# A change to a kernel

A Trainium2 kernel in raw Bass. Each change is traced through the code before it is run; then its result is given, and at the end why.

## The inputs

From the reference program:

~~~python
D_MODEL = 1024
BATCH = 1
SEQ = 512
DEPTH = 2
DEC_BATCH = 1
DEC_SEQ = 32
PAST_LEN = 1024
CHUNK = 64
Q_BLOCK = 128
N_MEM = 256
EPS = 1e-6
NEG_BIG = -1e30
EXP_CLIP = 80.0
FOX_HEADS = 8
FOX_DIM = 64
FOX_BIAS_INIT = 2.0
MLA_HEADS = 4
MLA_Q_RANK = 384
MLA_KV_RANK = 256
MLA_NOPE = 128
MLA_ROPE = 64
MLA_V = 128
ROPE_THETA = 10000.0
HG_HEADS = 4
HG_DK = 128
HG_DV = 128
X_HEADS = 4
X_DIM = 128
D_FF = 4 * D_MODEL
N_BRANCH = 3
BRANCH_W = 512
IN_SIZES = (FOX_HEADS * FOX_DIM, FOX_HEADS * FOX_DIM, FOX_HEADS * FOX_DIM, FOX_HEADS,
            MLA_Q_RANK, MLA_KV_RANK, MLA_ROPE,
            HG_HEADS * HG_DK, HG_HEADS * HG_DK, HG_HEADS * HG_DV, HG_HEADS * HG_DV,
            D_MODEL, D_MODEL, D_MODEL)
D_IN = sum(IN_SIZES)
kernel_name = 'hybrid_streaming_encoder_step'
~~~

The reference program's inputs, by name, type and shape:

~~~text
x_prompt: float32 [1, 512, 1024]
x_sample: float32 [1, 32, 1024]
cache_fox_k: float32 [2, 1, 1024, 8, 64]
cache_fox_v: float32 [2, 1, 1024, 8, 64]
cache_fox_logf: float32 [2, 1, 1024, 8]
cache_mla_ckv: float32 [2, 1, 1024, 256]
cache_mla_kpe: float32 [2, 1, 1024, 64]
state_hgrn: float32 [2, 1, 4, 128, 128]
cache_mem_k: float32 [2, 1, 256, 4, 128]
cache_mem_v: float32 [2, 1, 256, 4, 128]
mem_prompt: float32 [1, 256, 1024]
w_in: float32 [2, 1024, 7368]
b_fox: float32 [2, 8]
g_mla_q: float32 [2, 384]
w_mla_uq: float32 [2, 384, 768]
g_mla_kv: float32 [2, 256]
w_mla_ukv: float32 [2, 256, 1024]
g_hgrn_out: float32 [2, 128]
lb_hgrn: float32 [2, 512]
w_branch: float32 [2, 3, 512, 1024]
w_out: float32 [2, 1024, 1024]
w_xq: float32 [2, 1024, 512]
w_mem_k: float32 [2, 1024, 512]
w_mem_v: float32 [2, 1024, 512]
w_xo: float32 [2, 512, 1024]
w_up: float32 [2, 1024, 4096]
w_down: float32 [2, 4096, 1024]
g_norm: float32 [2, 6, 1024]
~~~

## The kernel

This version passes the check below. Parts that the changes do not touch are left out, as marked.

~~~python
from contextlib import ExitStack
import numpy as np
import concourse.bass as bass
from concourse import mybir
F32 = mybir.dt.float32
F32R = mybir.dt.float32r
U8 = mybir.dt.uint8
ALU = mybir.AluOpType
ACT = mybir.ActivationFunctionType
AX = mybir.AxisListType
P = 128
D_MODEL, SEQ, DEPTH, DEC_SEQ, PAST_LEN = 1024, 512, 2, 32, 1024
CHUNK, N_MEM, EPS, NEG_BIG, EXP_CLIP = 64, 256, 1e-6, -1e30, 80.0
FOX_HEADS, FOX_DIM = 8, 64
# ... lines 15 to 20 left out
NT = SEQ + DEC_SEQ
HALF = NT // 2
TB = SEQ // P
# ... lines 24 to 28 left out
CACHED = PAST_LEN + DEC_SEQ
RAW, SPLIT = 4, 2
MLP_GROUPS = D_FF // D_MODEL
C_FQ, C_FK, C_FV, C_FF = 0, 512, 1024, 1536
C_CQ = C_FF + FOX_HEADS
# ... lines 34 to 38 left out
K_ID, K_ONES, K_CAUSAL, K_CHUNK, K_SAMPLE, K_ROT = 0, 128, 256, 384, 512, 544
K_COS, K_SIN, K_RESET, K_SEL = 672, 672 + NT, 672 + 2 * NT, 672 + 3 * NT
K_HEAD = K_SEL + 256
K_END = K_HEAD + FOX_HEADS
V_NORM, V_CQ, V_CKV, V_HG, V_LB, V_ROWS = 0, 48, 51, 53, 54, 62
LEVELS = [64, 32, 16, 8, 4, 2, 1]
NL = len(LEVELS) + 1
LOW_ROWS = 32
BIG, SMALL = 2.0 ** 60, 2.0 ** -60
assert PAST_LEN % CHUNK == 0 and DEC_SEQ <= CHUNK
class Turns:
    def __init__(self):
        self.fills, self.uses, self.of = {}, {}, {}
    def add(self, bank, name, parts=1):
        assert name not in self.of, name
        fills, uses = self.fills.get(bank, 0), self.uses.get(bank, 0)
        self.fills[bank], self.uses[bank] = fills + parts, uses + 1
        self.of[name] = (bank, fills, uses, parts)
def weight_slots():
    s = []
    def w_in(col, n, name):
        s.extend(("w_in", 0, KT, col + P * i, P, [(name, i)]) for i in range(n))
    def branch(b):
        for j in range(KT // 2):
# ... lines 63 to 69 stand in the diff
    branch(1)
    w_in(C_HF, 4, "hf"), w_in(C_HG, 4, "hg"), w_in(C_HQ, 4, "hq"), w_in(C_HI, 4, "hi")
    branch(2)
    s.extend(("w_out", 0, KT, P * n, P, [("out", n)]) for n in range(KT))
    s.extend(("w_mem_k", 0, KT, P * n, P, [("memk", n)]) for n in range(4))
    s.extend(("w_mem_v", 0, KT, P * n, P, [("memv", n)]) for n in range(4))
    s.extend(("w_xq", 0, KT, P * n, P, [("xq", n)]) for n in range(4))
    s.extend(("w_xo", 0, 4, 256 * j, 256, [("xo", 2 * j), ("xo", 2 * j + 1)]) for j in range(4))
    for g in range(1):
        s.extend(("w_up", 0, KT, P * n, P, [("up", n)]) for n in range(KT))
        s.extend(("w_down", 0, KT, P * n, P, [("down", n)]) for n in range(KT))
    return s
SLOTS = weight_slots()
SLOT_OF = {name: n for n, s in enumerate(SLOTS) for name in s[5]}
MLP0 = SLOT_OF["up", 0]
MLP_N = 2 * KT
HG_STEP_U, HG_STEP_O = 0, 2
PREPARED = {
    "fox": {8 + 6 * j: ("foxs", 0, "KT", j) for j in range(4)},
    "mla": dict(zip((2, 4, 6, 8, 10, 12, 14, 16, 17), [("mlas", "ckvT", j) for j in range(4)] +
                    [("mlas", "kpeT", j) for j in range(2)] + [("mlas", "wukT", j) for j in range(2)] +
                    [("mlas", "qabs")])),
    "x": {4: ("xs", "KT", 0), 8: ("xs", "KT", 1)},
}
def prompt_units(heads, causal):
    return [(qb, h) for qb in range(TB) for h in range(heads)]
def plan_layer():
    t = Turns()
    count = {"g": 0, "t": 0}
    def gemm(*names):
        for n in names:
            t.add(f"G{count['g'] % 2}", n)
            count["g"] += 1
# ... lines 103 to 107 left out
    def tokens(kind):
        for tb in range(TB + 1):
            tr((kind, "tok", tb))
    def attention(kind, heads):
        n = TB * heads
        for i in range(n + 2):
            if i < n:
                t.add(f"A{i % 2}", (kind, "S", i))
            if 1 <= i <= n:
                gemm((kind, "PT", i - 1))
            if i >= 2 and (i - 2) % heads == 0:
                t.add("O", (kind, "O", (i - 2) // heads), heads)
            if i in PREPARED[kind]:
                t.add("T", PREPARED[kind][i])
    def sample(kind, banks=("A0", "A1", "T"), batches=3):
        for b in banks:
            t.add(b, (kind, "S", b))
        for j in range(batches):
            tr((kind, "PT", j))
        t.add("A0", (kind, "PV"))
    def to_features(kind):
        for f in range(4):
            tr((kind, "feat", f))
    def branch(b):
        for j in range(KT // 2):
# ... lines 133 to 144 stand in the diff
            t.add(b, (("foxs", g), "S", b))
        if g == 0:
            gemm(*[("foxs", 1, "KT", j) for j in range(4)])
        for j in range(3):
            tr((("foxs", g), "PT", j))
        t.add("A0", (("foxs", g), "PV"))
    to_features("fox")
    branch(0)
    gemm(*[("cq", n) for n in range(QT)])
    gemm(*[("ckv", n) for n in range(MT)], ("kpe", 0))
    stat(1), stat(2)
    t.add("A0", ("rot", 0, 0)), t.add("A1", ("rot", 0, 1))
    gemm(*[("qn", h) for h in range(4)], ("qpe", 0), ("qpe", 1))
    for j in (1, 2):
        t.add("A0", ("rot", j, 0)), t.add("A1", ("rot", j, 1))
    tokens("ckv")
    for h in range(4):
        gemm(("kn", h))
    for tb in range(TB):
        gemm(("vm", tb))
    attention("mla", MLA_HEADS)
    sample("mlas")
    t.add("A1", ("mlas", "o"))
    to_features("mla")
    branch(1)
    gemm(*[(k, n) for k in ("hf", "hg", "hq", "hi") for n in range(4)])
    tokens("hi")
# ... lines 172 to 220 left out
def hybrid_encoder(nc, A, O):
    with ExitStack() as ctx:
# ... lines 223 to 236 left out
        h_hi, h_lo = sb("h_hi", [P, KT, NT], F32R), sb("h_lo", [P, KT, NT], F32R)
# ... lines 238 to 253 left out
        M = alternatives(
            4 * RW,
            [("U", [P, KT, NT], F32)],
            [("fk_s", [DEC_SEQ, 512], F32), ("fo_tok", [P, TB, 512], F32), ("ncums", [FOX_HEADS, CACHED], F32),
             ("ncum_parts", [P, SEQ], F32R)])
        m_area = sb("m_area", [P, RW])
        R = alternatives(
# ... lines 261 to 264 left out
            [("fvT", [P, 4, NT], F32)],
# ... lines 266 to 270 left out
            [("hgap0", [P, 2176], F32), ("ho_tok", [P, TB, 512], F32), ("hsq", [P, HG_DIM], F32),
             ("hST", [P, TB, P], F32), ("hS0", [P, HG_HEADS, P], F32),
             ("hSf", [P, HG_HEADS, P], F32), ("hAT", [P, 2, TB, P], F32),
             ("hATs", [DEC_SEQ, 2, DEC_SEQ], F32), ("hkd", [P, NT], F32), ("hkdT", [P, TB, P], F32), ("hkdTs", [DEC_SEQ, P], F32),
# ... lines 275 to 279 left out
        S = alternatives(
            None,
            [("x_tok", [P, TB, D_MODEL], F32), ("xs_tok", [DEC_SEQ, D_MODEL], F32)],
            [("fq", [P, FOX_HEADS, NT], F32), ("fk", [P, 4, NT], F32), ("fv_tok", [P, TB, 512], F32),
             ("fv_s", [DEC_SEQ, 512], F32), ("fk_tok", [P, TB, 512], F32),
             ("foS", [P, 4, DEC_SEQ], F32), ("fq_new", [P, FOX_HEADS, DEC_SEQ], F32),
             ("flogT", [FOX_HEADS, NT], F32), ("flogf", [P, TB + 1, FOX_HEADS], F32), ("clogf", [P, CB, FOX_HEADS], F32)],
            [("ckv", [P, MT, NT], F32), ("wukv", [P, MT, 1024], F32),
             ("qn", [P, 4, NT], F32), ("qpe", [P, 2, NT], F32), ("kn", [P, 4, SEQ], F32),
             ("vm", [P, TB, 512], F32), ("ckv_s", [DEC_SEQ, 512], F32), ("moS", [P, 4, DEC_SEQ], F32),
# ... lines 290 to 297 left out
            [("hq", [P, 4, NT], F32), ("hf", [P, 4, NT], F32), ("hk", [P, 4, NT], F32), ("hg", [P, 4, NT], F32),
             ("hv", [P, TB, 512], F32), ("hv_s", [DEC_SEQ, 512], F32), ("ho_s", [DEC_SEQ, 512], F32),
             ("hE", [P, 2, NT], F32)],
            [("xq", [P, 4, NT], F32), ("mkT", [P, 4, N_MEM], F32), ("mvT", [P, 4, N_MEM], F32),
             ("mk_tok", [P, MB, 512], F32), ("mv_tok", [P, MB, 512], F32), ("xo_tok", [P, TB, 512], F32),
             ("xoS", [P, 4, DEC_SEQ], F32), ("xsK", [P, MB, 512], F32), ("xsV", [P, MB, 512], F32),
# ... lines 304 to 313 left out
        SCORES = psum[:, 4:7, :].rearrange("p a b -> p (a b)")
# ... lines 315 to 333 left out
        DMA = {n: sem("dma_" + n) for n in (
            "vecs", "state", "foxc", "wuq", "wukv", "mlac", "mem", "xsc", "clogf",
            "k_out", "v_out", "ckv_out", "mem_out", "out", "y_out")}
# ... lines 337 to 343 left out
        def filled(eng, name, part=None, t=plan, plus=0):
            bank, fills, _, parts = t.of[name]
            eng.wait_ge(FILLED[bank], fills + (parts if part is None else part) + plus)
        def emptied(eng, name, t=plan, plus=0):
            bank, _, uses, _ = t.of[name]
            eng.wait_ge(EMPTIED[bank], uses + 1 + plus)
# ... lines 350 to 360 left out
        def empty_sem(name, t=plan):
            return EMPTIED[t.of[name][0]]
        def both(tile):
            return tile.rearrange("p (a n) -> p a n", a=2)
        def g_tile(name, rows=P):
            return bank_of(name)[0:rows, :, 0:HALF]
# ... lines 367 to 380 left out
        SCALE = {"fox": 1.0, "mla": (MLA_NOPE + MLA_ROPE) ** -0.5, "x": X_DIM ** -0.5}
        SCALE[("foxs", 0)] = SCALE[("foxs", 1)] = 1.0
        SCALE["mlas"], SCALE["xs"] = SCALE["mla"], SCALE["x"]
        O_TOK = {"fox": M["fo_tok"], "mla": S["mo_tok"], "x": S["xo_tok"], "hg": R["ho_tok"]}
        O_S = {"fox": S["foS"], "mla": S["moS"], "x": S["xoS"]}
        r_hi, r_lo, U = R["r_hi"], R["r_lo"], M["U"]
# ... lines 387 to 391 left out
        def source(l, matrix, row, kt, col, cols):
            if matrix.startswith("w_branch"):
                w = A["w_branch"][bass.ds(l, 1), int(matrix[-1])]
            else:
                w = A["w_in" if matrix == "kpe" else matrix][bass.ds(l, 1)]
            w = w.rearrange("a r c -> (a r) c")
            return w[row if not isinstance(row, int) else slice(row, row + P * kt), col:col + cols] \
# ... lines 399 to 457 left out
        def level_view(tile, lv):
            w = 2 * LEVELS[lv]
            return tile[:, 0:SEQ if w > DEC_SEQ else NT].rearrange("p (b w) -> p b w", w=w)
# ... lines 461 to 484 left out
        def gemm(pe, name, hi, lo, cols=(0, NT), plus_s=0, plus_t=0, wait_h=None, kts=None, wait_r=None):
            s = SLOT_OF[name]
            _, _, kt, _, ccols, results = SLOTS[s]
            c = P * results.index(name)
            G = bank_free(pe, name, plus=plus_t)
            if c == 0:
                pe.wait_ge(weights_split, s + 1 + plus_s)
            whi = w_hi[:, s % SPLIT, :].rearrange("p (k c) -> p k c", k=kt)[:, :, c:c + P]
            wlo = w_lo[:, s % SPLIT, :].rearrange("p (k c) -> p k c", k=kt)[:, :, c:c + P]
            n = cols[1] - cols[0]
            parts = [(0, HALF), (HALF, NT)] if n == NT else [cols]
            order = [(k, a) for a in range(len(parts)) for k in range(kt)]
            if wait_h is not None or wait_r is not None:
                order = [(k, a) for k in range(kt) for a in range(len(parts))]
            for k, a in order:
                c0, c1 = parts[a]
                if a == 0 and wait_h is not None:
                    pe.wait_ge(h_lo_ready, wait_h + k + 1)
                if a == 0 and wait_r is not None:
                    pe.wait_ge(r_lo_ready, wait_r + (k + 1))
                dst = G[:, a, 0:c1 - c0]
                pe.matmul(dst, whi[:, k, :], hi[:, k, c0:c1], start=k == 0, stop=False)
                pe.matmul(dst, whi[:, k, :], lo[:, k, c0:c1], start=False, stop=False)
                last = pe.matmul(dst, wlo[:, k, :], hi[:, k, c0:c1], start=False, stop=k == kt - 1)
            last.then_inc(fill_sem(name), 1)
# ... lines 510 to 521 left out
        def tokens(pe, kind, tiles):
            for tb in range(TB + 1):
                c0, c1 = (P * tb, P * tb + P) if tb < TB else (SEQ, NT)
                bank = bank_free(pe, (kind, "tok", tb))
                at = 0
                for tile in tiles:
                    rows = tile.shape[0]
                    last = pe.transpose(bank[0:c1 - c0, at:at + rows], tile[:, c0:c1], ident[0:rows, 0:rows])
                    at += rows
                last.then_inc(fill_sem((kind, "tok", tb)), 1)
# ... lines 532 to 537 left out
                    scores(pe, qb, h, dst).then_inc(fill_sem((kind, "S", i)), 1)
# ... lines 539 to 561 left out
                bank = bank_free(pe, (kind, "PT", j))
                for tile, at in blocks:
                    cols = tile.shape[1]
                    last = pe.transpose(bank[0:cols, at:at + P], tile, ident)
                last.then_inc(fill_sem((kind, "PT", j)), 1)
            emptied(pe, (kind, "PT", (n_keys - 1) // 512))
        def to_features(pe, kind):
            emptied(pe, (kind, "O", TB - 1))
            for f in range(4):
                transposes(pe, (kind, "feat", f),
                           [(O_TOK[kind][:, tb, P * f:P * f + P], P * tb) for tb in range(TB)])
        def branch(pe, b):
            for n in range(0, KT, 2):
                gemm(pe, ("gate", b, n), h_hi, h_lo)
                gemm(pe, ("gate", b, n + 1), h_hi, h_lo)
                if n == 0 and b < 2:
                    emptied(pe, (("fox", "mla")[b], "feat", 3))
                elif n == 0:
                    pe.wait_ge(r_lo_ready, 4)
                gemm(pe, ("br", b, n), r_hi, r_lo)
                gemm(pe, ("br", b, n + 1), r_hi, r_lo)
        def fox_cached_v(g):
            return R["fVc"] if g == 0 else S["fk_tok"][:, :, :].rearrange("p a (b c) -> p (a b) c", b=2)
        def chunks(name_banks):
# ... lines 586 to 602 stand in the diff
                name = ("flogf", tb)
                pe.matmul(bank_free(pe, name)[0:c1 - c0, 0:FOX_HEADS], S["flogT"][:, c0:c1],
                          ident[0:FOX_HEADS, 0:FOX_HEADS], start=True, stop=True).then_inc(fill_sem(name), 1)
            pe.wait_ge(DMA["clogf"], 16)
            for j in range(2):
                name = ("clogf", j)
                bank = bank_free(pe, name)
                for b in range(4):
# ... lines 611 to 616 stand in the diff
                n = dst.shape[1]
                pe.matmul(dst, head_rows[:, h:h + 1].to_broadcast([P, P]), M["ncum_parts"][:, 0:n],
                          start=True, stop=True)
                return pe.matmul(dst, fq[:, h, P * qb:P * qb + P], fk[:, h // 2, 0:n],
                                 start=False, stop=True, skip_group_check=True)
            def cached_keys(name):
                _, g, _, j = name
                f, half = j // 2, j % 2
                if j == 0:
                    pe.wait_ge(DMA["foxc"], 48 + 16 * g)
                transposes(pe, name, [(R["fKc"][:, 4 * half + b, P * f:P * f + P], P * b) for b in range(4)])
            attention(pe, "fox", scores, lambda b, h: S["fv_tok"][:, b, 64 * h:64 * h + 64], FOX_DIM, cached_keys)
            for g in range(2):
                kind = ("foxs", g)
                for j in (2, 3):
                    emptied(pe, ("foxs", g, "KT", j))
                for bank, c0, c1 in chunks(("A0", "A1", "T")):
                    dst = bank_free(pe, (kind, "S", bank))
                    pe.matmul(dst[:, 0:c1 - c0], SEL[:, P * g:P * g + P], M["ncums"][:, c0:c1],
                              start=True, stop=True)
                    for f in range(2):
                        k = R["fKT"][:, f, c0:c1] if c0 < PAST_LEN else fk[:, 2 * g + f, SEQ:NT]
                        q = S["fq_new"][:, :, :].rearrange("p h n -> p (h n)")
                        q = q[:, 64 * (2 * g + f):64 * (2 * g + f) + 64]
                        last = pe.matmul(dst[64 * f:64 * f + 64, 0:c1 - c0], q, k,
                                         start=False, stop=True, skip_group_check=True)
                    last.then_inc(fill_sem((kind, "S", bank)), 1)
# ... lines 644 to 649 left out
                for f in range(2):
# ... lines 651 to 655 left out
                    last = pe.matmul(out, S["fv_s"][:, c:c + P], PTs[0:DEC_SEQ, CB, 64 * f:64 * f + 64],
# ... lines 657 to 665 left out
        def pe_mla(pe):
            ckv, kpe, wukv, qn, qpe = S["ckv"], R["kpe"], S["wukv"], S["qn"], S["qpe"]
            cq, kn, vm = S["cq"], S["kn"], S["vm"]
            for n in range(QT):
                gemm(pe, ("cq", n), h_hi, h_lo)
            for n in range(MT):
                gemm(pe, ("ckv", n), h_hi, h_lo)
            gemm(pe, ("kpe", 0), h_hi, h_lo)
# ... lines 674 to 679 left out
            for n in range(6):
                name = ("qn", n) if n < 4 else ("qpe", n - 4)
                G = bank_free(pe, name)
# ... lines 683 to 694 left out
            tokens(pe, "ckv", [ckv[:, 0, :], ckv[:, 1, :], kpe[0:MLA_ROPE, :]])
            pe.wait_ge(DMA["wukv"], 16)
            for h in range(4):
                G = bank_free(pe, ("kn", h))
# ... lines 699 to 702 left out
            for tb in range(TB):
                G = bank_free(pe, ("vm", tb))
# ... lines 705 to 750 left out
            for c in range(MT):
# ... lines 752 to 754 left out
                last = pe.matmul(dst[:, P * c:P * c + P], S["ckv_s"][:, P * c:P * c + P],
                                 S["msPT"][0:DEC_SEQ, CB, :], start=False, stop=True)
# ... lines 757 to 766 left out
        def pe_hgrn(pe):
            hq, lc, hk = S["hq"], S["hf"], S["hk"]
            for kind in ("hf", "hg", "hq", "hi"):
                for n in range(4):
                    gemm(pe, (kind, n), h_hi, h_lo)
            emptied(pe, ("hi", 3)), emptied(pe, ("hi", 2))
            tokens(pe, "hi", [R["hviT"][:, n, :] for n in range(4)])
            emptied(pe, ("hi", "tok", TB)), emptied(pe, ("hi", "tok", TB - 1))
            def products(h, lv):
                name = ("hgA", h, lv)
                G = bank_free(pe, name)
# ... lines 778 to 787 left out
                if diagonal or LEVELS[lv] < DEC_SEQ:
                    last = pe.matmul(G[0:DEC_SEQ, 1, 0:DEC_SEQ], k[:, SEQ:NT], q[:, SEQ:NT], start=True, stop=True)
# ... lines 790 to 800 left out
            def outputs(h):
# ... lines 802 to 815 left out
                pe.matmul(dst[0:DEC_SEQ, 0:P], R["hATs"][:, h % 2, :], S["hv_s"][:, P * h:P * h + P],
                          start=True, stop=False)
                pe.matmul(dst[0:DEC_SEQ, 0:P], R["hqd"][:, SEQ:NT], R["hS0"][:, h, :], start=False, stop=True) \
# ... lines 819 to 838 left out
        def pe_layer(pe):
# ... lines 840 to 851 left out
            for n in range(KT):
                if n % (KT // 2) == 0:
                    memory_transposes(4 * n // KT), memory_transposes(4 * n // KT + 1)
                gemm(pe, ("out", n), h_hi, h_lo, wait_h=KT if n == 0 else None)
# ... lines 856 to 863 left out
            gemm(pe, ("xq", 0), h_hi, h_lo, wait_h=2 * KT)
# ... lines 865 to 868 left out
            for n in range(1, 4):
                gemm(pe, ("xq", n), h_hi, h_lo)
# ... lines 871 to 901 left out
            with pe.Fori(0, MLP_GROUPS) as g:
                for n in range(KT):
                    gemm(pe, ("up", n), h_hi, h_lo, plus_s=g * MLP_N, plus_t=g * (MLP_N // 2),
# ... lines 905 to 909 left out
        def act_code():
            n = [0]
            def chain(ins):
                ins.then_inc(scalar_chain, 1)
                n[0] += 1
# ... lines 915 to 919 left out
            def rs_of(act, k, features):
                for a in range(2):
                    name = ("stat", k, a)
                    filled(act, name)
                    nc.scalar.activation(acc[:, a * HALF:(a + 1) * HALF], bank_of(name)[:, 0:HALF], ACT.Ln,
                                         bias=eps[:, 0:1], scale=1.0 / features).then_inc(empty_sem(name), 1)
                emptied(act, ("stat", k, 1)), emptied(act, ("stat", k, 0))
                exp(rs, acc, scale=-0.5).then_inc(rs_ready, 1)
            def h_high(act, base, tiles=range(KT)):
                for t in tiles:
                    act.wait_ge(h32_ready, base + t + 1)
                    copy(h_hi[:, t, :], sq[:, t, :]).then_inc(h_hi_ready, 1)
            def evacuate(act, name, out):
                filled(act, name)
                copy(out, g_tile(name, out.shape[0])).then_inc(empty_sem(name), 1)
            def square_and_keep(act, name, sq_tile, keep):
                filled(act, name)
                nc.scalar.activation(both(sq_tile), g_tile(name), ACT.Square).then_inc(square_ready, 1)
                copy(both(keep), g_tile(name)).then_inc(empty_sem(name), 1)
# ... lines 939 to 954 left out
            def attention(act, kind):
                units = prompt_units(HEADS[kind], kind != "x")
                for i in range(len(units) + 3):
                    if i < len(units):
# ... lines 959 to 962 left out
                        exp(eg[:, i % 2, 0:nk], bank_of((kind, "S", i))[:, 0:nk], bias=negmax[:, i:i + 1],
                            scale=SCALE[kind], accum_out=rsum[:, i:i + 1]).then_inc(empty_sem((kind, "S", i)), 1)
# ... lines 965 to 975 left out
            def sample(act, kind, n_keys, o_out, prepared=()):
                Ps, PTs = SBUF_P[kind]
                act.wait_ge(row_max, RMAX[kind] + 1)
                for j, c0 in enumerate(range(0, n_keys, 512)):
                    c1 = min(c0 + 512, n_keys)
                    name = (kind, "S", ("A0", "A1", "T")[j])
                    exp(Ps[:, c0:c1], SCORES[:, c0:c1], bias=negmax[:, 63:64], scale=SCALE[kind],
# ... lines 983 to 985 left out
                for j, c0 in enumerate(range(0, n_keys, 512)):
# ... lines 987 to 992 left out
                    else:
                        copy(PTs[0:DEC_SEQ, 4 * j, :], bank_of(name)[0:DEC_SEQ, 0:P]).then_inc(empty_sem(name), 1)
                name = (kind, "PV")
                filled(act, name)
                if kind[0] == "foxs":
                    pv = bank_of(name)[:, 0:P].rearrange("p (f j n) -> p f j n", f=2, j=2)
                    chain(copy(o_out[0:64], pv[0:64, :, 0, :]))
# ... lines 1000 to 1009 left out
                    copy(r_hi[:, f, 0:SEQ], bank_of(name)).then_inc(o_hi_ready, 1)
            def gates(act, b):
                for m in range(KT):
                    filled(act, ("gate", b, m))
                    if m >= 2:
                        emptied(act, ("br", b, m - 2))
                    exp(both(eg[:, m % 2, :]), g_tile(("gate", b, m)), scale=-1.0) \
                        .then_inc(empty_sem(("gate", b, m)), 1)
            def store(act, name, l, prompt, sample, key="out"):
                if prompt is not None:
                    dst = O["p_" + name][bass.ds(l, 1), 0]
                    dst = dst.rearrange("a s h d -> (a s) (h d)") if len(dst.shape) == 4 else \
                        dst.rearrange("a s c -> (a s) c")
                    act.dma_start(dst.rearrange("(b p) c -> p b c", p=P), prompt).then_inc(DMA[key], 16)
                if sample is not None:
                    dst = O["s_" + name][bass.ds(l, 1), 0]
                    dst = dst.rearrange("a s h d -> (a s) (h d)") if len(dst.shape) == 4 else \
                        dst.rearrange("a s c -> (a s) c")
                    act.dma_start(dst, sample).then_inc(DMA[key], 16)
            def act_lb(act):
                act.wait_ge(hz_vector, 1)
                exp(small[:, 8:16], small[:, 0:8]).then_inc(hz_scalar, 1)
            def cached(name, l, c0, c1):
                src = layer_of(name, l)[:, 0]
                src = src.rearrange("a s h d -> (a s) (h d)") if len(src.shape) == 4 else \
# ... lines 1035 to 1051 stand in the diff
                nc.scalar.activation(both(S["flogT"][:, :]), g_tile(name, FOX_HEADS), ACT.Identity,
                                     bias=bfox[:, 0:1]).then_inc(empty_sem(name), 1)
                act.wait_ge(ff_vector, 1)
                chain(exp(eg[0:FOX_HEADS, 0, :], eg[0:FOX_HEADS, 0, :], scale=-1.0))
# ... lines 1056 to 1061 stand in the diff
                store(act, "fox_v", l, S["fv_tok"][:, :, :], S["fv_s"][:, :], "v_out")
                load(act, R["fKc"][:, :, :], cached("cache_fox_k", l, 0, 256), "foxc")
# ... lines 1064 to 1071 stand in the diff
                    sample(act, ("foxs", g), CACHED, S["foS"][:, 2 * g:2 * g + 2, :],
                           [("foxs", 1, "KT", j) for j in range(4)] if g == 0 else [])
                emptied(act, (("foxs", 1), "PV"))
                o_high(act, "fox")
                emptied(act, ("fox", "feat", 3))
                act.wait_ge(DMA["v_out"], 64)
                for k in range(QT):
                    uq = layer_of("w_mla_uq", l).rearrange("a r (h c) -> (a r) h c", h=4)[P * k:P * k + P]
                    load(act, S["wuqn"][:, k, :, :], uq[:, :, 0:MLA_NOPE], "wuq")
                    load(act, S["wuqp"][:, k, :, :], uq[:, :, MLA_NOPE:], "wuq")
                load(act, S["wukv"][:, :, :], layer_of("w_mla_ukv", l).rearrange("a r c -> (a r) c")
                     .rearrange("(k p) c -> p k c", p=P), "wukv")
                gates(act, 0)
            def act_mla(act, l):
                for m in range(QT):
                    square_and_keep(act, ("cq", m), S["msq"][:, m, :], S["cq"][:, m, :])
                act.wait_ge(square_sum_ready, 2)
                for m in range(MT):
                    square_and_keep(act, ("ckv", m), S["msq"][:, m, :], S["ckv"][:, m, :])
                emptied(act, ("br", 0, KT - 1))
                emptied(act, ("br", 0, KT - 2))
                evacuate(act, ("kpe", 0), both(R["kpe"][:, :]))
                load(act, R["ckvc"][:, :, :], cached("cache_mla_ckv", l, 0, 256), "mlac")
                kp = R["kpec"][:, :, :].rearrange("p b (t c) -> p b t c", t=2)
# ... lines 1096 to 1099 left out
                for m in range(6):
                    name = ("qn", m) if m < 4 else ("qpe", m - 4)
                    evacuate(act, name, both(S["qn"][:, m, :] if m < 4 else S["qpe"][:, m - 4, :]))
# ... lines 1103 to 1108 left out
                store(act, "mla_ckv", l, o[:, :, 0:256], S["ckv_s"][:, 0:256], "ckv_out")
                store(act, "mla_kpe", l, o[:, :, 256:320], S["ckv_s"][:, 256:320], "ckv_out")
# ... lines 1111 to 1119 left out
            def act_hgrn(act, l):
# ... lines 1121 to 1123 left out
                for m in range(4):
                    evacuate(act, ("hf", m), both(hf[:, m, :]))
                def other(kind, m):
                    if kind == "hq":
                        evacuate(act, ("hq", m), both(S["hq"][:, m, :]))
                    elif kind == "hi":
                        if m == 0:
                            emptied(act, ("br", 1, KT - 1)), emptied(act, ("br", 1, KT - 2))
                        evacuate(act, ("hi", m), both(R["hviT"][:, m, :]))
                    else:
                        filled(act, ("hg", m))
                        exp(both(S["hg"][:, m, :]), g_tile(("hg", m)), scale=-1.0).then_inc(empty_sem(("hg", m)), 1)
                others = [(kind, m) for kind in ("hg", "hq", "hi") for m in range(4)]
                ta, tb_, tc, td, te = eg[:, 0, :], eg[:, 1, :], acc, rs, hE[:, 0, :]
                for h in range(HG_HEADS):
                    act.wait_ge(hz_vector, 2 + 3 * h)
                    chain(exp(ta, ta, scale=-1.0))
                    wait_chain(act)
                    chain(nc.scalar.activation(tb_, ta, ACT.Ln, bias=1.0))
# ... lines 1143 to 1145 left out
                    chain(nc.scalar.activation(tc, tc, ACT.Ln))
                    chain(nc.scalar.activation(td, td, ACT.Ln))
                    exp(hk[:, h, :], te, scale=-1.0).then_inc(hz_scalar, 1)
# ... lines 1149 to 1152 left out
                def keep_kd(h):
# ... lines 1154 to 1159 left out
                    copy(R["hkdTs"][:, :], bank_of(name)[0:DEC_SEQ, 0:P]).then_inc(empty_sem(name), 1)
                def keep_outputs(h):
                    prompt, new = ("hg", "O", h), ("hg", "Os", h)
                    filled(act, prompt), filled(act, new)
                    blocks = [(bank_of(prompt)[:, P * tb:P * tb + P], P) for tb in range(TB)] + \
                        [(bank_of(new)[0:DEC_SEQ, 0:P], DEC_SEQ)]
                    for tb, (o, rows) in enumerate(blocks):
                        chain(nc.scalar.activation(R["hsq"][0:rows, :], o, ACT.Square,
                                                   accum_out=small[0:rows, tb:tb + 1]))
                        wait_chain(act)
                    for rows, c0, c1 in ((P, 0, TB), (DEC_SEQ, TB, TB + 1)):
                        rms = small[0:rows, c0:c1]
                        chain(nc.scalar.activation(rms, rms, ACT.Ln, bias=eps[0:rows, 0:1], scale=1.0 / HG_DIM))
                    wait_chain(act)
                    for rows, c0, c1 in ((P, 0, TB), (DEC_SEQ, TB, TB + 1)):
                        chain(exp(small[0:rows, c0:c1], small[0:rows, c0:c1], scale=-0.5))
                    wait_chain(act)
                    for tb, (o, rows) in enumerate(blocks):
                        out = R["ho_tok"][:, tb, P * h:P * h + P] if tb < TB else S["ho_s"][:, P * h:P * h + P]
                        ins = nc.scalar.activation(out, o, ACT.Copy, scale=small[0:rows, tb:tb + 1])
                        if tb < TB - 1:
                            chain(ins)
                        else:
                            ins.then_inc(empty_sem(prompt if tb < TB else new), 1)
                for h in range(HG_HEADS):
                    for lv, half in enumerate(LEVELS):
                        i = h * len(LEVELS) + lv
                        n_tok = SEQ if 2 * half > DEC_SEQ else NT
                        e = hE[:, i % 2, 0:n_tok].rearrange("p (b w) -> p b w", w=2 * half)
                        act.wait_ge(hl_diff, i + 1)
                        chain(exp(e[:, :, half:], e[:, :, half:]))
                        exp(e[:, :, 0:half], e[:, :, 0:half], scale=-1.0).then_inc(hl_exp, 1)
# ... lines 1192 to 1195 left out
                        if lv == 5:
                            act.wait_ge(hd_diff, h + 1)
                            chain(exp(R["hqd"][:, :], hf[:, h, :]))
                            chain(exp(R["hkd"][:, :], R["hkd"][:, :], scale=-1.0))
                            lcp = hf[:, h, 0:SEQ].rearrange("p (b w) -> p b w", w=P)
                            chain(exp(small[:, 16:16 + TB], lcp[:, :, P - 1]))
# ... lines 1202 to 1218 left out
            def act_cross(act, l):
                filled(act, ("gate", 2, KT - 1)), filled(act, ("br", 2, KT - 1))
                for m in range(KT):
                    emptied(act, ("br", 2, m))
                    copy(h_hi[:, m, :], U[:, m, :]).then_inc(h_hi_ready, 1)
# ... lines 1224 to 1248 left out
                for kind, tile in (("mem_k", S["mk_tok"]), ("mem_v", S["mv_tok"])):
                    emptied(act, (kind.replace("_", ""), "tok", 1)), emptied(act, (kind.replace("_", ""), "tok", 0))
                    store(act, kind, l, tile[:, :, :], None, "mem_out")
                for m in range(4):
                    evacuate(act, ("xq", m), both(S["xq"][:, m, :]))
# ... lines 1254 to 1269 left out
            def act_mlp(act):
                with act.Fori(0, MLP_GROUPS) as g:
                    plus = g * (MLP_N // 2)
                    for m in range(KT):
# ... lines 1274 to 1279 left out
                        nc.scalar.activation(both(S["t1"][:, m % 2, :]), g_tile(name), ACT.Relu) \
# ... lines 1281 to 1304 left out
        def dve_code():
            n = [0]
            V = nc.vector
            def step(v, ins):
                n[0] += 1
                ins.then_inc(vector_chain, 1)
                v.wait_ge(vector_chain, n[0])
            def square_sum(v, k, tiles):
                base = SQ0[k]
                for t in range(1, NORMS[k]):
                    v.wait_ge(square_ready, base + t + 1)
                    first = tiles[:, 0, :] if t == 1 else acc
                    ins = V.tensor_tensor(acc, first, tiles[:, t, :], ALU.add)
                    if t < NORMS[k] - 1:
                        step(v, ins)
                    else:
                        ins.then_inc(square_sum_ready, 1)
            def low(v, t, base, src):
                v.wait_ge(h_hi_ready, base + t + 1)
                V.tensor_tensor(h_lo[:, t, :], src[:, t, :], h_hi[:, t, :].bitcast(F32), ALU.subtract) \
# ... lines 1325 to 1335 left out
            def to_tokens(v, kind, prompt, sample, cols):
                for tb in range(TB + 1):
                    name = (kind, "tok", tb)
                    filled(v, name)
                    dst = prompt[:, tb, 0:cols] if tb < TB else sample[:, 0:cols]
                    V.tensor_copy(dst, bank_of(name)[0:dst.shape[0], 0:cols]).then_inc(empty_sem(name), 1)
            def attention(v, kind, mask, dv):
# ... lines 1343 to 1353 left out
                for i, (qb, h) in enumerate(units):
# ... lines 1355 to 1360 left out
                    ins = V.tensor_reduce(negmax[:, i:i + 1], bank[:, 0:nk], AX.X, ALU.max, negate=True)
                    if SCALE[kind] != 1.0:
                        step(v, ins)
                        ins = V.tensor_scalar_mul(negmax[:, i:i + 1], negmax[:, i:i + 1], SCALE[kind])
                    ins.then_inc(row_max, 1)
# ... lines 1366 to 1368 left out
            def sample(v, kind, n_keys, masked):
# ... lines 1370 to 1372 left out
                if masked:
                    new = SCORES[:, PAST_LEN:CACHED]
                    step(v, V.tensor_tensor(new, new, cst[:, K_SAMPLE:K_SAMPLE + DEC_SEQ], ALU.add))
                ins = V.tensor_reduce(negmax[:, 63:64], SCORES[:, 0:n_keys], AX.X, ALU.max, negate=True)
                if SCALE[kind] != 1.0:
                    step(v, ins)
                    ins = V.tensor_scalar_mul(negmax[:, 63:64], negmax[:, 63:64], SCALE[kind])
                ins.then_inc(row_max, 1)
# ... lines 1381 to 1395 left out
            def merge(v, b):
                for m in range(KT):
# ... lines 1398 to 1402 left out
                    filled(v, name)
                    if b == 0:
                        V.tensor_tensor(both(U[:, m, :]), g_tile(name), both(e), ALU.mult).then_inc(empty_sem(name), 1)
                    else:
                        step(v, V.tensor_tensor(both(e), g_tile(name), both(e), ALU.mult))
                        V.tensor_tensor(U[:, m, :], U[:, m, :], e, ALU.add).then_inc(empty_sem(name), 1)
            def vectors(v):
                name = ("vec",)
                filled(v, name)
                V.tensor_copy(gT[:, 0:V_ROWS], bank_of(name)[:, 0:V_ROWS]).then_inc(empty_sem(name), 1)
                emptied(v, name)
            def lower_bound(v):
                l0, l1 = gT[:, V_LB:V_LB + 4], gT[:, V_LB + 4:V_LB + 8]
                step(v, V.tensor_tensor(small[:, 16:20], l0, l1, ALU.max))
                step(v, V.tensor_tensor(small[:, 0:4], l0, small[:, 16:20], ALU.subtract))
                V.tensor_tensor(small[:, 4:8], l1, small[:, 16:20], ALU.subtract).then_inc(hz_vector, 1)
                v.wait_ge(hz_scalar, 1)
                step(v, V.tensor_tensor(small[:, 16:20], small[:, 8:12], small[:, 12:16], ALU.add))
                step(v, V.reciprocal(small[:, 20:24], small[:, 16:20]))
                step(v, V.tensor_tensor(small[:, 8:12], small[:, 8:12], small[:, 20:24], ALU.mult))
                step(v, V.tensor_tensor(small[:, 12:16], small[:, 12:16], small[:, 20:24], ALU.mult))
                step(v, V.tensor_scalar(small[:, 16:20], small[:, 8:12], lbsel[:, 0:1], None, ALU.mult))
                step(v, V.scalar_tensor_tensor(small[:, 24:28], small[:, 12:16], lbsel[:, 1:2], small[:, 16:20],
                                               ALU.mult, ALU.add))
# ... lines 1427 to 1442 stand in the diff
                    filled(v, name)
                    V.tensor_copy(S["flogf"][0:rows, tb, :], bank_of(name)[0:rows, 0:FOX_HEADS]) \
                        .then_inc(empty_sem(name), 1)
                v.wait_ge(ff_vector, 2)
                step(v, V.memset(e0, 1.0))
                parts, ncums = M["ncum_parts"], M["ncums"]
                step(v, V.tensor_tensor_scan(e1[:, 0:SEQ], e0[:, 0:SEQ], flog[:, 0:SEQ], 0.0, ALU.mult, ALU.subtract))
                high = parts[0:FOX_HEADS, :]
# ... lines 1451 to 1458 stand in the diff
                    init = 0.0 if j == 0 else ncums[:, 511:512]
                    V.tensor_tensor_scan(ncums[:, 512 * j:512 * j + 512], e0[:, 0:512], bank_of(name)[0:FOX_HEADS, :],
                                         init, ALU.mult, ALU.subtract).then_inc(empty_sem(name), 1)
# ... lines 1462 to 1467 stand in the diff
                o_low(v, "fox")
                merge(v, 0)
            def rope(v, j, tile):
                t = eg[:, 0, :]
                for a in range(2):
                    name = ("rot", j, a)
                    c = slice(a * HALF, (a + 1) * HALF)
                    filled(v, name)
                    V.tensor_tensor(t[:, c], bank_of(name)[:, 0:HALF], SIN[:, c], ALU.mult).then_inc(empty_sem(name), 1)
                    emptied(v, name)
                step(v, V.tensor_tensor(tile, tile, COS, ALU.mult))
                V.tensor_tensor(tile, tile, t, ALU.add).then_inc(rope_ready, 1)
                v.wait_ge(rope_ready, j + 1)
            def dve_mla(v):
                cq, ckv = S["cq"], S["ckv"]
                for k, nt, tile, col in ((1, QT, cq, V_CQ), (2, MT, ckv, V_CKV)):
                    square_sum(v, k, S["msq"])
                    v.wait_ge(rs_ready, k + 1)
                    for t in range(nt):
                        ins = V.scalar_tensor_tensor(tile[:, t, :], tile[:, t, :], gT[:, col + t:col + t + 1], rs,
                                                     ALU.mult, ALU.mult)
                        if k == 1 and t == nt - 1:
                            ins.then_inc(cqn_ready, 1)
                        else:
                            step(v, ins)
# ... lines 1493 to 1495 left out
                to_tokens(v, "ckv", S["mo_tok"], S["ckv_s"], 320)
# ... lines 1497 to 1501 left out
            def dve_hgrn(v):
# ... lines 1503 to 1530 left out
                def scale(i):
# ... lines 1532 to 1541 left out
                def choose(h, lv):
# ... lines 1543 to 1546 left out
                    G = bank_of(name)
                    mask = masks[:, lv, :].unsqueeze(1).to_broadcast([P, TB, P])
                    ins = V.copy_predicated(AT[:, h % 2, :, :], mask, G[:, 0, :].rearrange("p (b t) -> p b t", b=TB))
                    if lv == NL - 1 or LEVELS[lv] < DEC_SEQ:
                        ins = V.copy_predicated(ATs[:, h % 2, :], masks[0:DEC_SEQ, lv, 0:DEC_SEQ],
                                                G[0:DEC_SEQ, 1, 0:DEC_SEQ])
                    ins.then_inc(empty_sem(name), 1)
# ... lines 1554 to 1584 left out
                to_tokens(v, "hi", S["hv"], S["hv_s"], 512)
                v.wait_ge(zeros_ready, 4)
                for i, (h, lv) in enumerate(items):
                    scale(i)
# ... lines 1589 to 1607 left out
                for f in range(4):
# ... lines 1609 to 1618 left out
                    V.scalar_tensor_tensor(e[:, SEQ:NT], bank_of(name)[:, 0:DEC_SEQ], g, hg[:, f, SEQ:NT],
# ... lines 1620 to 1660 left out
            def dve_mlp(v):
                for t in range(KT):
                    step(v, V.memset(U[:, t, :], 0.0))
                with v.Fori(0, MLP_GROUPS) as g:
# ... lines 1665 to 1675 left out
                    for m in range(KT):
                        name = ("down", m)
                        filled(v, name, plus=plus)
                        V.tensor_tensor(both(U[:, m, :]), both(U[:, m, :]), g_tile(name), ALU.add) \
# ... lines 1680 to 1772 left out
_INS = ["x_prompt", "x_sample", "cache_fox_k", "cache_fox_v", "cache_fox_logf", "cache_mla_ckv", "cache_mla_kpe",
        "state_hgrn", "cache_mem_k", "cache_mem_v", "mem_prompt", "w_in", "b_fox", "g_mla_q", "w_mla_uq",
        "g_mla_kv", "w_mla_ukv", "g_hgrn_out", "lb_hgrn", "w_branch", "w_out", "w_xq", "w_mem_k", "w_mem_v",
        "w_xo", "w_up", "w_down", "g_norm"]
_OUTS = {
    "y_prompt": (1, SEQ, D_MODEL), "y_sample": (1, DEC_SEQ, D_MODEL),
    "p_fox_k": (DEPTH, 1, SEQ, FOX_HEADS, FOX_DIM), "p_fox_v": (DEPTH, 1, SEQ, FOX_HEADS, FOX_DIM),
# ... lines 1780 to 1782 left out
    "s_fox_k": (DEPTH, 1, DEC_SEQ, FOX_HEADS, FOX_DIM), "s_fox_v": (DEPTH, 1, DEC_SEQ, FOX_HEADS, FOX_DIM),
    "s_fox_logf": (DEPTH, 1, DEC_SEQ, FOX_HEADS), "s_mla_ckv": (DEPTH, 1, DEC_SEQ, MLA_KV_RANK),
    "s_mla_kpe": (DEPTH, 1, DEC_SEQ, MLA_ROPE), "s_hgrn_state": (DEPTH, 1, HG_HEADS, HG_DIM, HG_DIM),
}
def shape_constants():
# ... lines 1788 to 1793 left out
    j = np.arange(DEC_SEQ)
    c[:, K_SAMPLE:K_SAMPLE + DEC_SEQ] = np.where((i % DEC_SEQ)[:, None] >= j[None, :], 0.0, NEG_BIG)
# ... lines 1796 to 1802 left out
    pos = np.concatenate([np.arange(SEQ), PAST_LEN + np.arange(DEC_SEQ)]).astype(np.float32)
# ... lines 1804 to 1838 left out
~~~

## The check

Each version is built for the chip and then run in the instruction-level simulator with its race detector on. The run must end, and the outputs must be finite and agree with the reference within bounds. A version can fail by a data race, a semaphore race, a deadlock, NaN or inf, wrong values, a read of memory that it has not written, or a refusal by the build. The simulator fills memory that was never written with NaN and refuses most reads of bytes that still belong to an earlier tile.

## Change 1, to the kernel above

~~~diff
--- before.py
+++ after.py
@@ -63,7 +63,7 @@
             for n in (2 * j, 2 * j + 1):
                 s.append(("w_in", 0, KT, C_GATE + D_MODEL * b + P * n, P, [("gate", b, n)]))
             s.append((f"w_branch{b}", 0, 4, 256 * j, 256, [("br", b, 2 * j), ("br", b, 2 * j + 1)]))
-    w_in(C_FQ, 4, "fq"), w_in(C_FK, 4, "fk"), w_in(C_FV, 4, "fv"), w_in(C_FF, 1, "ff")
+    w_in(C_FF, 1, "ff"), w_in(C_FQ, 4, "fq"), w_in(C_FK, 4, "fk"), w_in(C_FV, 4, "fv")
     branch(0)
     w_in(C_CQ, QT, "cq"), w_in(C_CKV, MT, "ckv")
     s.append(("kpe", 0, KT, C_KPE, MLA_ROPE, [("kpe", 0)]))
@@ -133,12 +133,14 @@
             gemm(("gate", b, 2 * j), ("gate", b, 2 * j + 1), ("br", b, 2 * j), ("br", b, 2 * j + 1))
     tr(("vec",))
     stat(0)
-    gemm(*[("fq", n) for n in range(4)], *[("fk", n) for n in range(4)], *[("fv", n) for n in range(4)])
-    gemm(("ff", 0))
-    tokens("fk"), tokens("fv")
+    gemm(("ff", 0), *[("fq", n) for n in range(4)])
     for tb in range(TB + 1):
         tr(("flogf", tb))
     tr(("clogf", 0)), tr(("clogf", 1))
+    gemm(*[("fk", n) for n in range(4)], ("fv", 0))
+    tokens("fk")
+    gemm(*[("fv", n) for n in range(1, 4)])
+    tokens("fv")
     attention("fox", FOX_HEADS)
     for g in range(2):
         for b in ("A0", "A1", "T"):
@@ -586,17 +588,9 @@
             return list(zip(name_banks, (0, 512, 1024), (512, 1024, CACHED)))
         def pe_fox(pe):
             fq, fk = S["fq"], S["fk"]
+            gemm(pe, ("ff", 0), h_hi, h_lo, wait_h=0)
             for n in range(4):
-                gemm(pe, ("fq", n), h_hi, h_lo, wait_h=0 if n == 0 else None)
-            for n in range(4):
-                gemm(pe, ("fk", n), h_hi, h_lo)
-            for n in range(4):
-                gemm(pe, ("fv", n), h_hi, h_lo)
-            gemm(pe, ("ff", 0), h_hi, h_lo)
-            emptied(pe, ("fk", 3))
-            tokens(pe, "fk", [fk[:, n, :] for n in range(4)])
-            emptied(pe, ("fv", 3))
-            tokens(pe, "fv", [R["fvT"][:, n, :] for n in range(4)])
+                gemm(pe, ("fq", n), h_hi, h_lo)
             pe.wait_ge(ff_vector, 2)
             for tb in range(TB + 1):
                 c0, c1 = (P * tb, P * tb + P) if tb < TB else (SEQ, NT)
@@ -611,6 +605,15 @@
                     last = pe.matmul(bank[0:FOX_HEADS, P * b:P * b + P], S["clogf"][:, 4 * j + b, :], ident,
                                      start=True, stop=True)
                 last.then_inc(fill_sem(name), 1)
+            for n in range(4):
+                gemm(pe, ("fk", n), h_hi, h_lo)
+            gemm(pe, ("fv", 0), h_hi, h_lo)
+            emptied(pe, ("fk", 3))
+            tokens(pe, "fk", [fk[:, n, :] for n in range(4)])
+            for n in range(1, 4):
+                gemm(pe, ("fv", n), h_hi, h_lo)
+            emptied(pe, ("fv", 3))
+            tokens(pe, "fv", [R["fvT"][:, n, :] for n in range(4)])
             pe.wait_ge(ncum_ready, 1)
             emptied(pe, ("fv", "tok", TB))
             def scores(pe, qb, h, dst):
@@ -1035,17 +1038,6 @@
                     src.rearrange("a s c -> (a s) c")
                 return src[:, c0:c1].rearrange("(b p) c -> p b c", p=P)
             def act_fox(act, l):
-                for m in range(4):
-                    filled(act, ("fq", m))
-                    for j in range(2):
-                        r = slice(64 * j, 64 * j + 64)
-                        ins = nc.scalar.activation(both(S["fq"][r, 2 * m + j, :]), g_tile(("fq", m))[r], ACT.Copy,
-                                                   scale=FOX_DIM ** -0.5)
-                        ins.then_inc(empty_sem(("fq", m)), 1) if j else chain(ins)
-                for m in range(4):
-                    evacuate(act, ("fk", m), both(S["fk"][:, m, :]))
-                for m in range(4):
-                    evacuate(act, ("fv", m), both(R["fvT"][:, m, :]))
                 name = ("ff", 0)
                 filled(act, name)
                 act.wait_ge(DMA["vecs"], VECS)
@@ -1056,6 +1048,19 @@
                 wait_chain(act)
                 nc.scalar.activation(eg[0:FOX_HEADS, 1, :], eg[0:FOX_HEADS, 0, :], ACT.Ln, bias=1.0) \
                     .then_inc(ff_scalar, 1)
+                for m in range(4):
+                    filled(act, ("fq", m))
+                    for j in range(2):
+                        r = slice(64 * j, 64 * j + 64)
+                        ins = nc.scalar.activation(both(S["fq"][r, 2 * m + j, :]), g_tile(("fq", m))[r], ACT.Copy,
+                                                   scale=FOX_DIM ** -0.5)
+                        ins.then_inc(empty_sem(("fq", m)), 1) if j else chain(ins)
+                emptied(act, ("flogf", TB)), emptied(act, ("flogf", TB - 1))
+                store(act, "fox_logf", l, S["flogf"][:, 0:TB, :], S["flogf"][0:DEC_SEQ, TB, :], "v_out")
+                for m in range(4):
+                    evacuate(act, ("fk", m), both(S["fk"][:, m, :]))
+                for m in range(4):
+                    evacuate(act, ("fv", m), both(R["fvT"][:, m, :]))
                 emptied(act, ("fk", "tok", TB)), emptied(act, ("fk", "tok", TB - 1))
                 store(act, "fox_k", l, S["fk_tok"][:, :, :], M["fk_s"][:, :], "k_out")
                 emptied(act, ("fv", "tok", TB)), emptied(act, ("fv", "tok", TB - 1))
@@ -1064,8 +1069,6 @@
                 load(act, R["fVc"][:, :, :], cached("cache_fox_v", l, 0, 256), "foxc")
                 act.wait_ge(DMA["k_out"], 32)
                 load(act, fox_cached_v(1), cached("cache_fox_v", l, 256, 512), "foxc")
-                emptied(act, ("flogf", TB)), emptied(act, ("flogf", TB - 1))
-                store(act, "fox_logf", l, S["flogf"][:, 0:TB, :], S["flogf"][0:DEC_SEQ, TB, :], "v_out")
                 attention(act, "fox")
                 load(act, R["fKc"][:, :, :], cached("cache_fox_k", l, 256, 512), "foxc")
                 for g in range(2):
@@ -1427,16 +1430,11 @@
                 step(v, V.tensor_scalar(small[:, 28:32], small[:, 24:28], -1.0, 1.0, ALU.mult, ALU.add))
             def dve_fox(v):
                 e0, e1, flog = eg[0:FOX_HEADS, 0, :], eg[0:FOX_HEADS, 1, :], S["flogT"][:, :]
-                for j in range(2):
-                    r = slice(64 - 64 * j, 128 - 64 * j)
-                    step(v, V.memset(S["fq"][r, :, :].rearrange("p (m t) n -> p m t n", t=2)[:, :, j, :], 0.0))
                 step(v, V.memset(M["ncum_parts"][:, :].bitcast(F32), 0.0))
                 emptied(v, ("ff", 0))
                 V.scalar_tensor_tensor(e0, flog, -1.0, flog, ALU.mult, ALU.max).then_inc(ff_vector, 1)
                 v.wait_ge(ff_scalar, 1)
                 V.scalar_tensor_tensor(flog, flog, 0.0, e1, ALU.min, ALU.subtract).then_inc(ff_vector, 1)
-                to_tokens(v, "fk", S["fk_tok"], M["fk_s"], 512)
-                to_tokens(v, "fv", S["fv_tok"], S["fv_s"], 512)
                 for tb in range(TB + 1):
                     rows = P if tb < TB else DEC_SEQ
                     name = ("flogf", tb)
@@ -1451,8 +1449,6 @@
                 step(v, V.tensor_copy(high, e1[:, 0:SEQ]))
                 step(v, V.tensor_tensor(parts[LOW_ROWS:LOW_ROWS + FOX_HEADS, :], e1[:, 0:SEQ], high.bitcast(F32),
                                         ALU.subtract))
-                emptied(v, ("fq", 3)), emptied(v, ("fq", 2))
-                step(v, V.tensor_copy(S["fq_new"][:, :, :], S["fq"][:, :, SEQ:NT]))
                 for j in range(2):
                     name = ("clogf", j)
                     filled(v, name)
@@ -1462,6 +1458,13 @@
                     emptied(v, name)
                 V.tensor_tensor_scan(ncums[:, PAST_LEN:CACHED], e0[:, 0:DEC_SEQ], flog[:, SEQ:NT],
                                      ncums[:, PAST_LEN - 1:PAST_LEN], ALU.mult, ALU.subtract).then_inc(ncum_ready, 1)
+                for j in range(2):
+                    r = slice(64 - 64 * j, 128 - 64 * j)
+                    step(v, V.memset(S["fq"][r, :, :].rearrange("p (m t) n -> p m t n", t=2)[:, :, j, :], 0.0))
+                emptied(v, ("fq", 3)), emptied(v, ("fq", 2))
+                step(v, V.tensor_copy(S["fq_new"][:, :, :], S["fq"][:, :, SEQ:NT]))
+                to_tokens(v, "fk", S["fk_tok"], M["fk_s"], 512)
+                to_tokens(v, "fv", S["fv_tok"], S["fv_s"], 512)
                 attention(v, "fox", cst[:, K_CAUSAL:K_CAUSAL + P], FOX_DIM)
                 for g in range(2):
                     sample(v, ("foxs", g), CACHED, True)
~~~

### Trace

1. Hunks in diff order.
- `weight_slots`: the `ff` slot moves from after `fv` to before `fq`. These slots are 128 columns each, and the count is unchanged.
- `plan_layer`: G-bank turns become ff, fq0-3, fk0-3, fv0, fv1-3. The `tr` turns become flogf x5, clogf x2, fk tok x5, fv tok x5.
- `pe_fox`: `ff` goes first with `wait_h=0`, then fq. The fk and fv gemms and their transposes now follow clogf.
- `act_fox`: the ff chain goes first, then fq, then the wait for flogf and the `fox_logf` store, then the fk and fv evacuations.
- `dve_fox`: the zeroing of `fq`, the `fq_new` copy and both `to_tokens` calls move behind `ncum_ready`.

2. Do the slots match PE order? New slots, counted from the layer's start, are ff, fq0-3, fk0-3, fv0-3. PE issues ff, four fq, four fk, fv0, then `for n in range(1, 4)`. `weights_split, s + 1` is therefore met in rising order. Four plus nine slots keep their total of 13, so `s % SPLIT` for everything from `branch(0)` on is unchanged. The loader and splitter lines are left out.

3. Do the bank turns match? There are 13 gemms before and 13 after, so later G parity holds. From an even start: ff G0, fq0 G1, fq1 G0, fq2 G1, fq3 G0, fk0 G1, fk1 G0, fk2 G1, fk3 G0, fv0 G1, fv1 G0, fv2 G1, fv3 G0. ACT empties in the same order. For the transposing turns, 17 precede and 17 follow; PE issues flogf, clogf, fk tok, fv tok, and DVE drains them in that order. The body of `tr` is left out, but plan and use agree whatever its bank choice.

4. Is `wait_h=0` legal on ff? It only changes the `(k, a)` order and waits `h_lo_ready` at 1 to 8. The two halves are `G[:, a, ...]`, the same form fq0 had. No later gemm reads an `h` tile before these waits, since PE takes them in program order.

5. Could ACT, PE and DVE deadlock?
- PE fills ff. ACT drains it into `flogT`. DVE passes `emptied(v, ("ff", 0))` and raises `ff_vector` to 1. ACT does exp and Ln and raises `ff_scalar`. DVE raises `ff_vector` to 2.
- Meanwhile PE runs fq0 in G1 and fq1 in G0 (ff is emptied before any DVE wait), then needs fq0 drained for fq2. ACT reaches that after `ff_scalar`, which needs nothing from fq.
- After fq3, PE waits `ff_vector, 2`, then issues flogf. DVE is already at its flogf loop. ACT waits flogf 4 and 3, both drained by DVE without ACT's help.
- clogf: PE waits `DMA["clogf"], 16`; its issuing line is left out. DVE drains both banks.
- fk0 needs fq2 drained; fk2 needs fk0 drained, and ACT is then past the flogf wait. No cycle appears.
- Last trips: fk tok needs DVE in `to_tokens`. DVE first waits only for fq3 and fq2, which ACT drained before the flogf wait. fv1 needs fk3, fv2 needs fv0, fv3 needs fv1, all from ACT, which waits on fk tok only after fv3.

6. Does PE see all of `fk` and `fvT` before transposing? For fk, fv0 in G1 waits for fk2, and `emptied(pe, ("fk", 3))` covers G0. For fv, only `emptied(pe, ("fv", 3))` on G0 remains; previously ff followed and its bank wait covered fv2. Is fv2's write now open? Both evacuations are ACT instructions, fv2 before fv3. The Trainium skill's PSUM page states ScalarE and VectorE queues are strict FIFO, and its TensorE page repeats that ACT and DVE are strict FIFO. That is queue order, so completion needs another support. The printed code has one: `chain(exp(e[:, :, half:], ...))` is followed by an exp of the other half, and only the second carries `hl_exp`, while a whole-tile consumer counts `hl_exp`. Also `branch` waits only `("fox", "mla")[b], "feat", 3` and then reads all four feature tiles. These support publication by a later increment of the same engine, without stating it as a rule. This is the thinnest ordering of the change.

7. Removed cover: the old `wait_chain` in the ff code came after the fq copies, and so collected their j = 0 halves. Now those halves have only the j = 1 increment behind them. PE reads `fq` after `emptied(pe, ("fv", "tok", TB))`, which DVE signals after its own waits on fq3 and fq2. The j = 0 halves ride on the same ACT order as step 6. The bank reuse by fq2 after fq0 never had `wait_chain` in between, so that part is unaltered.

8. `fq` zeroing: DVE writes rows 64-127 for even heads and rows 0-63 for odd heads; ACT writes the complementary rows. No overlap. Can PE read before the zeroing? `ncum_ready` now fires earlier than the memsets, so it no longer protects them. PE's next line, `emptied(pe, ("fv", "tok", TB))`, does: each memset is a `step` whose completion DVE itself waits for before the token copies. The same closes `fq_new`, read later still.

9. Token tiles: with flogf moved ahead, nothing explicit on PE awaits fv tok 3 in the other bank before attention; it is emptied by DVE before tok 4, with the ordering of step 6. PE needs `fv_tok` block 3 only for qb = 3, many DVE turns later.

10. `eg`: DVE sets e0 to 1 after `ff_vector, 2`, when ACT's Ln reading e0 has signalled `ff_scalar`. ACT's next `eg` writes come in attention, behind scores that wait for `ncum_ready`. The DVE reads of e0 and e1 precede that increment.

11. Store of `flogf`: both banks are awaited first. `v_out` receives 32 from logf and 32 from fox_v; the printed wait is still 64 before `wuqn` loads. `k_out` keeps its 32.

12. Reuse of S and M: `flogT` is now ACT's first S write, behind filled ff, the same place fq0 held. `ncum_parts` is still the first M write on DVE; `ncums` follows it. Operands are all unchanged in shape and engine, so no new legality question arises.

13. Weighing: no cycle, no unset read and no value change was found. The riskiest access is PE's read of `fvT[:, 2, :]`, closed by `emptied(pe, ("fv", 3))` together with ACT's order, as the passing code does at feat 3. Were that order not credited, a data race would come first. The forecast is a pass.

Verdict before the run: it passes the check (chance of passing: 80 in 100).

### Result

The version passed the check.

## Why change 1 passed

A near version read memory that it had not written, or went out of bounds:

~~~text
RuntimeError: Attempt to read data for sbuf tensor fq (id: 70) accessed memory that's potentially conflicting with
  - x_tok (line 236, 
~~~

From that version to this one:

~~~diff
--- before.py
+++ after.py
@@ -1459,9 +1459,9 @@
                 V.tensor_tensor_scan(ncums[:, PAST_LEN:CACHED], e0[:, 0:DEC_SEQ], flog[:, SEQ:NT],
                                      ncums[:, PAST_LEN - 1:PAST_LEN], ALU.mult, ALU.subtract).then_inc(ncum_ready, 1)
-                emptied(v, ("fq", 3)), emptied(v, ("fq", 2))
-                step(v, V.tensor_copy(S["fq_new"][:, :, :], S["fq"][:, :, SEQ:NT]))
                 for j in range(2):
                     r = slice(64 - 64 * j, 128 - 64 * j)
                     step(v, V.memset(S["fq"][r, :, :].rearrange("p (m t) n -> p m t n", t=2)[:, :, j, :], 0.0))
+                emptied(v, ("fq", 3)), emptied(v, ("fq", 2))
+                step(v, V.tensor_copy(S["fq_new"][:, :, :], S["fq"][:, :, SEQ:NT]))
                 to_tokens(v, "fk", S["fk_tok"], M["fk_s"], 512)
                 to_tokens(v, "fv", S["fv_tok"], S["fv_s"], 512)
~~~

`S["fq"]` is filled by two engines. ACT writes only rows `slice(64 * j, 64 * j + 64)` of head `2 * m + j`; DVE's two `V.memset` steps write the complementary 64 rows as zeros. `V.tensor_copy(S["fq_new"][:, :, :], S["fq"][:, :, SEQ:NT])` reads all 128 rows of all eight heads, so it needs both writers.

Change 1 moves the memsets and the copy behind `ncum_ready`, with the memsets first. Each memset is a `step`, which waits on `vector_chain`; `emptied(v, ("fq", 3)), emptied(v, ("fq", 2))` then covers ACT's halves. In the kernel before the change, the memsets opened `dve_fox`, ahead of everything.

The near version put the copy before the memsets. Half of each head's rows then still belonged to the earlier alternative of `S`, whose first tile is `x_tok`. The message names `fq` as the tensor read and `x_tok` as the conflict; the reading instruction is not named, but it is likely this copy, the only use that the differing lines reorder against the memsets. The rule, from the check's description and the message, is that most reads of bytes still held by an earlier tile are refused.

PE's read of `fq` comes after `emptied(pe, ("fv", "tok", TB))`, which follows the memsets in DVE's program.

On a chip. No chip run of this version is shown, and a pass in the simulator leaves that open.

The trace in hindsight. The forecast was right. Step 8 came closest: it matched the complementary rows and closed PE's later read by the fv token wait. It did not set the DVE copy's own read of `fq` against the memsets just above it; "The same closes `fq_new`, read later still" speaks of the tile's later reader, so the most fragile order went unnamed, and step 13 chose `fvT` as the riskiest access.

Recounted: 13 gemms, 17 transposing turns (five `flogf`, two `clogf`, ten token tiles), 64 on `v_out`.

Step 6 rested partly on left-out lines, since the `hl_exp` consumer's body is not printed; step 5 left the clogf load unseen. The pass settles, for the simulator only, the doubt over `fvT[:, 2, :]` and finds no deadlock.

To carry over. When a zero fill and a copy of the same tile are moved together, check that every writer of the copied rows, the zero fill included, still precedes the copy, particularly where the tile overlays an earlier alternative.
